# A change to a kernel

A Trainium2 kernel in Tile. Each change is traced through the code before it is run; then its result is given, and at the end why.

## The inputs

From the reference program:

~~~python
D_MODEL = 2048
BATCH = 1
SEQ = 512
DEPTH = 1
PLE_DIM = 256
RW_HEADS = 16
RW_HEAD_DIM = 64
RW_WIDTH = RW_HEADS * RW_HEAD_DIM
DECAY_LORA = 64
AAA_LORA = 64
FOX_HEADS = 16
FOX_HEAD_DIM = 64
FOX_WIDTH = FOX_HEADS * FOX_HEAD_DIM
Q_BLOCK = 128
NORM_EPS = 1e-6
GN_EPS = 64e-5
RW_COLS = 4 * RW_WIDTH + DECAY_LORA + AAA_LORA
FOX_COLS = 4 * FOX_WIDTH + FOX_HEADS
GATE_COLS = 2 * D_MODEL
N_IN = RW_COLS + FOX_COLS + GATE_COLS
kernel_name = 'hybrid_rwkv7_fox_gated_merge'
_first_inputs = setup_inputs
_narrow_inputs = setup_inputs
~~~

The reference program's inputs, by name, type and shape:

~~~text
x: float32 [1, 512, 2048]
p: float32 [1, 1, 512, 256]
norm_g: float32 [1, 2048]
w_in: float32 [1, 2048, 12432]
rw_shift_mu: float32 [1, 4224]
rw_w0: float32 [1, 1024]
rw_w_lora_up: float32 [1, 64, 1024]
rw_a0: float32 [1, 1024]
rw_a_lora_up: float32 [1, 64, 1024]
rw_k_k: float32 [1, 1024]
rw_k_a: float32 [1, 1024]
rw_r_k: float32 [1, 16, 64]
rw_ln_g: float32 [1, 1024]
rw_ln_b: float32 [1, 1024]
fox_b_f: float32 [1, 16]
w_up_rwkv: float32 [1, 1024, 2048]
w_up_fox: float32 [1, 1024, 2048]
w_out: float32 [1, 2048, 2048]
ple_proj: float32 [1, 256, 2048]
ple_gate_w: float32 [1, 2048, 2048]
ple_norm_g: float32 [1, 2048]
final_norm_g: float32 [2048]
~~~

## The kernel

This version passes the check below. Parts that the changes do not touch are left out, as marked.

~~~python
import math
from contextlib import ExitStack
import numpy as np
import concourse.bass as bass
import concourse.tile as tile
from concourse import mybir
from concourse.masks import make_identity
F32 = mybir.dt.float32
F32R = mybir.dt.float32r
AF = mybir.ActivationFunctionType
ALU = mybir.AluOpType
AX = mybir.AxisListType
PSUM = bass.MemoryType.PSUM
DRAM = bass.MemoryType.DRAM
P = 128
T = 512
D = 2048
KT = D // P
NPAIR = 8
NC = 8
C0 = math.exp(-0.5)
NORM_EPS = 1e-6
GN_EPS = 64e-5
NEG = -3.0e38
EARLY = 6
PC_NG, PC_PNG, PC_FNG = 0, 16, 32
PC_MU = 48
PC_W0, PC_A0, PC_KK, PC_KA, PC_RK = 81, 89, 97, 105, 113
PC_LNG, PC_LNB = 121, 137
PC_BF = 153
PC_N = 154
LAT = 1.0
class Tensor:
    def __init__(self, eng):
        self.eng, self.t = eng, 0.0
    def matmul(self, out, lhsT, rhs, start, stop):
        m, n = lhsT.free_size(), rhs.free_size()
        self.eng.matmul(out, lhsT, rhs, start=start, stop=stop)
        if rhs.dtype == F32R:
            self.t += max(m / 1.2, n / 2.4) + 3
        else:
            self.t += max(2 * m / 1.2, 4 * n / 2.4) + 6
    def transpose(self, out, in_, ident):
        self.eng.transpose(out, in_, ident)
        self.t += 110
class Streams:
    WAIT = "wait"
    def __init__(self, pe):
        self.pe, self.live = pe, []
    def spawn(self, gen):
        self.live.append([self.pe.t, gen])
    def drive(self, main):
        waiting = False
        while True:
# ... lines 55 to 65 left out
            try:
                waiting = next(main) == self.WAIT
            except StopIteration:
                break
        assert not self.live
def build(tc, a, out, dbg=None):
    nc = tc.nc
    ctx = ExitStack()
    dbg = dbg or {}
    v, s, g, dma = nc.vector, nc.scalar, nc.gpsimd, nc.sync
    pe = Tensor(nc.tensor)
    const = ctx.enter_context(tc.tile_pool(name="const", bufs=1))
    wp = ctx.enter_context(tc.tile_pool(name="wp", bufs=3))
    dr = ctx.enter_context(tc.tile_pool(name="dr", bufs=2, space=DRAM))
    act = ctx.enter_context(tc.tile_pool(name="act", bufs=32))
    psm = ctx.enter_context(tc.tile_pool(name="psm", bufs=2, space=PSUM))
    slabs = []
    AHEAD = 4
    made = [0]
    def plan(src, n, nk=KT, slab=8):
        ids = []
        for c in range(0, nk, slab):
            k = min(slab, nk - c)
            raw = [src[n, :, c * P : (c + k) * P], None]
            for j in range(0, k, 4):
                ids.append(len(slabs))
                slabs.append([raw, j, min(4, k - j), None])
        return ids
    def piece(i):
        while made[0] <= min(i + min(AHEAD, 1 + i), len(slabs) - 1):
            one = slabs[made[0]]
            raw, j, k, _ = one
            if raw[1] is None:
                w = raw[0].free_size()
                raw[1] = wp.tile([P, 1024], F32, tag="raw", bufs=2, name=f"raw{made[0]}")
                dma.dma_start(raw[1][:, :w], raw[0])
            n = k * P
            src = raw[1][:, j * P : j * P + n]
            hi = wp.tile([P, 512], F32R, tag="hi", bufs=5, name=f"hi{made[0]}")
            lo = wp.tile([P, 512], F32R, tag="lo", bufs=5, name=f"lo{made[0]}")
            s.copy(hi[:, :n], src)
            v.tensor_tensor(lo[:, :n], src, hi[:, :n].bitcast(F32), op=ALU.subtract)
            one[3] = (hi, lo)
            made[0] += 1
        return slabs[i][3]
    def step(ps, w, x, start, stop):
        pe.matmul(ps, w[0], x[0], start=start, stop=False)
        pe.matmul(ps, w[0], x[1], start=False, stop=False)
        pe.matmul(ps, w[1], x[0], start=False, stop=stop)
    def product(ps, ids, xs):
        n = len(xs)
        for kt in range(n):
            hi, lo = piece(ids[kt // 4])
            k = slice((kt % 4) * P, (kt % 4 + 1) * P)
            step(ps, (hi[:, k], lo[:, k]), xs[kt], kt == 0, kt == n - 1)
            yield
    def psmain(name):
        return psm.tile([P, T], F32, tag="main", name=name)
    w_lora, w_rw, w_fx, w_gate, w_up, w_out, w_pp, w_pg = [], {}, {}, {}, {}, [], [], []
    def lay_plan():
        first, second = plan(a["w_lora"], 0, slab=4), plan(a["w_mix"], 0, slab=4)
        slabs[:] = [slabs[i] for pair in zip(first, second) for i in pair]
        w_lora.extend(range(0, 8, 2))
        w_rw[0, 0] = range(1, 8, 2)
        for p in range(NPAIR):
            for i in range(4):
                if (p, i) != (0, 0):
                    w_rw[p, i] = plan(a["w_mix"], 8 * p + i)
            for i in range(4):
                w_fx[p, i] = plan(a["w_mix"], 8 * p + 4 + i)
        for n in range(KT + EARLY):
            if n < KT:
                w_gate[0, n] = plan(a["w_gate"], n)
            if n >= EARLY:
                w_up[0, n - EARLY] = plan(a["w_up_rw"], n - EARLY, 8)
        for n in range(KT):
            w_gate[1, n] = plan(a["w_gate"], KT + n)
            w_up[1, n] = plan(a["w_up_fox"], n, 8)
        for n in range(KT):
            w_out.append(plan(a["w_out"], n))
        for n in range(KT):
            if n % 4 == 0:
                w_pp.append(plan(a["w_pp"], n // 4, 8))
            w_pg.append(plan(a["w_pg"], n))
    lay_plan()
    pc = const.tile([P, PC_N], F32, name="pc")
    nc.scalar.dma_start(pc, a["pc"])
    ident = const.tile([P, P], F32, name="ident")
    make_identity(nc, ident)
    ones = const.tile([P, P], F32, name="ones")
    g.memset(ones, 1.0)
    bones = const.tile([P, P], F32, name="bones")
    g.memset(bones, 0.0)
    g.memset(bones[0:64, 0:64], 1.0)
    g.memset(bones[64:128, 64:128], 1.0)
    incl = const.tile([P, P], F32, name="incl")
    g.affine_select(out=incl, in_=ones, pattern=[[1, P]], compare_op=ALU.is_ge, fill=0.0, base=0, channel_multiplier=-1)
    sm = const.tile([P, P], F32, name="sm")
    for h in range(2):
        hs = slice(64 * h, 64 * h + 64)
        g.affine_select(out=sm[hs, 0:64], in_=ones[hs, 0:64], pattern=[[1, 64]], compare_op=ALU.is_gt, fill=0.0, base=0, channel_multiplier=-1)
        g.affine_select(out=sm[hs, 64:128], in_=ones[hs, 0:64], pattern=[[1, 64]], compare_op=ALU.is_ge, fill=0.0, base=0, channel_multiplier=-1)
    rmask = const.tile([P, NC, 64], F32, name="rmask")
    g.memset(rmask, 1.0)
    g.memset(rmask[:, :, 0:1], 0.0)
    ninit = const.tile([P, 8, 32], F32, name="ninit")
# ... lines 172 to 175 left out
    mhalf = const.tile([P, NC], F32, name="mhalf")
    g.memset(mhalf, -0.5)
    omu = const.tile([P, 33], F32, name="omu")
    v.tensor_scalar(omu, pc[:, PC_MU : PC_MU + 33], -1.0, 1.0, op0=ALU.mult, op1=ALU.add)
    hwa = const.tile([P, 16], F32, name="hwa")
    v.tensor_scalar(hwa, pc[:, PC_W0 : PC_W0 + 16], 0.5, None, op0=ALU.mult)
    omka = const.tile([P, 8], F32, name="omka")
    v.tensor_scalar(omka, pc[:, PC_KA : PC_KA + 8], -1.0, 1.0, op0=ALU.mult, op1=ALU.add)
    def rsqrt_mean(pool, ps, dst):
        m = pool.tile([P, T], F32, tag="sq", bufs=2, name="rs_m")
        y2 = pool.tile([P, T], F32, tag="sq", bufs=2, name="rs_y2")
        v.tensor_scalar(m, ps, 1.0 / D, NORM_EPS, op0=ALU.mult, op1=ALU.add)
        s.activation(dst, m, AF.Ln)
        s.activation(dst, dst, AF.Exp, scale=-0.5)
        v.tensor_tensor(y2, dst, dst, op=ALU.mult)
        v.tensor_tensor(y2, y2, m, op=ALU.mult)
        v.tensor_scalar(y2, y2, -0.5, 1.5, op0=ALU.mult, op1=ALU.add)
        v.tensor_tensor(dst, dst, y2, op=ALU.mult)
    rb = const.tile([P, T], F32, name="rb")
    la = const.tile([P, T], F32, name="la")
    lup = const.tile([P, 1024], F32, name="lup")
    cq = const.tile([P, 4, 16], F32, name="cq")
    cdr = dr.tile([16, T], F32, tag="cdr", bufs=1, name="cdr")
    ydr_rw = [dr.tile([P, T], F32, tag=f"yrw{p}", bufs=1, name=f"yrw{p}") for p in range(NPAIR)]
    ydr_fx = [dr.tile([P, T], F32, tag=f"yfx{p}", bufs=1, name=f"yfx{p}") for p in range(NPAIR)]
    sigp = ctx.enter_context(tc.tile_pool(name="sigp", bufs=2))
    mix = ExitStack()
    psx = mix.enter_context(tc.tile_pool(name="psx", bufs=1, space=PSUM))
    def shifted(pool, ps, mi, dst):
        zt = pool.tile([P, T + 1], F32, tag="zt", bufs=2, name=f"zt{mi}")
        g.memset(zt[:, 0:1], 0.0)
        v.tensor_tensor(zt[:, 1 : T + 1], ps, rb, op=ALU.mult)
        s.activation(dst, zt[:, 1 : T + 1], AF.Copy, scale=omu[:, mi : mi + 1])
        v.scalar_tensor_tensor(dst, zt[:, 0:T], pc[:, PC_MU + mi : PC_MU + mi + 1], dst, op0=ALU.mult, op1=ALU.add)
    xs = []
    small = {}
    def prelude():
        pre = ExitStack()
        xin = pre.enter_context(tc.tile_pool(name="xin", bufs=2))
        wf = xin.tile([P, 256], F32, bufs=1, name="wf")
        wfh = xin.tile([P, 256], F32R, bufs=1, name="wfh")
        wfl = xin.tile([P, 256], F32R, bufs=1, name="wfl")
# ... lines 218 to 221 left out
        acc = xin.tile([P, T], F32, bufs=1, name="acc")
        ps_l, ps_r = psmain("lora"), psmain("rw0_0")
        ps_f = psx.tile([P, T], F32, tag="A", bufs=2, name="fl")
        def load(kt):
            xt = xin.tile([P, T], F32, tag="xt", bufs=8, name=f"x{kt}")
            dma.dma_start(xt, a["xT"][kt])
            xh = act.tile([P, T], F32R, tag="b", name=f"xh{kt}")
            xl = act.tile([P, T], F32R, tag="b", name=f"xl{kt}")
# ... lines 230 to 235 left out
            else:
                sq = xin.tile([P, T], F32, tag="sq", bufs=2, name=f"sq{kt}")
                s.activation(sq, xt, AF.Square)
                g.tensor_tensor(acc, acc, sq, op=ALU.add)
        for kt in range(KT):
            while len(xs) <= min(kt + kt // 2, KT - 1):
                load(len(xs))
            if kt == 13:
                ps = psx.tile([P, T], F32, tag="A", bufs=2, name="ssq")
# ... lines 245 to 256 left out
        zf = sigp.tile([P, T], F32, tag="sg", bufs=2, name="zf")
# ... lines 258 to 261 left out
    def forget_gates():
        zf = small["zf"]
        yield 8000
        pt = psx.tile([P, 4, 16], F32, tag="A", bufs=2, name="zft")
        for i in range(4):
            pe.transpose(pt[:, i, :], zf[0:16, i * P : (i + 1) * P], ident[0:16, 0:16])
        u, e, q, w, lf = (const.tile([P, 4, 16], F32, name=f"fl_{n}") for n in "ueqwf")
        v.tensor_copy(u, pt)
        s.activation(e, u, AF.Abs)
        s.activation(e, e, AF.Exp, scale=-1.0)
        v.tensor_scalar(q, e, 2.0, None, op0=ALU.add)
        v.reciprocal(q, q)
        v.tensor_tensor(e, e, q, op=ALU.mult)
        v.tensor_tensor(q, e, e, op=ALU.mult)
        g.memset(w, 2.0 / 19)
        for n in range(17, 0, -2):
            v.tensor_tensor(w, w, q, op=ALU.mult)
            v.tensor_scalar(w, w, 2.0 / n, None, op0=ALU.add)
        v.tensor_tensor(w, w, e, op=ALU.mult)
        v.scalar_tensor_tensor(lf, u, 0.0, w, op0=ALU.min, op1=ALU.subtract)
        yield 11000
        pcq = psx.tile([P, 4, 16], F32, tag="A", bufs=2, name="pcq")
        for i in range(4):
            for j in range(i + 1):
                pe.matmul(pcq[:, i, :], incl if j == i else ones, lf[:, j, :], start=(j == 0), stop=(j == i))
        v.tensor_copy(cq, pcq)
        yield 1500
        pcr = psx.tile([16, T], F32, tag="A", bufs=2, name="pcr")
        for i in range(4):
            pe.transpose(pcr[:, i * P : (i + 1) * P], cq[:, i, :], ident)
        cr = sigp.tile([P, T], F32, tag="sg", bufs=2, name="cr")
        v.tensor_copy(cr[0:16], pcr)
        dma.dma_start(cdr, cr[0:16])
    def b2(name):
        return big.tile([P, T], F32, tag="b2", bufs=10, name=name)
    def b4(shape, name):
        return big.tile(shape, F32, tag="b4", bufs=8, name=name)
    def psa(shape, name):
        return psx.tile(shape, F32, tag="A", bufs=2, name=name)
    def c3(t):
        return t.rearrange("p (c t) -> p c t", t=64)
    def rw_mixer(p, r, k, vv, gg):
        col = lambda base: pc[:, base + p : base + p + 1]
        sg = b2(f"sg{p}")
        s.activation(sg, gg, AF.Tanh, scale=0.5)
        v.scalar_tensor_tensor(sg, sg, 1.0, gg, op0=ALU.add, op1=ALU.mult)
# ... lines 308 to 316 left out
        pw = big.tile([P, NC, 65], F32, tag="pw", bufs=1, name=f"pw{p}")
        g.memset(pw[:, :, 0:1], 1.0)
        s.activation(pw[:, :, 1:65], c3(lcs), AF.Exp, scale=-C0)
        s.activation(lcs, lcs, AF.Exp, scale=C0)
        ip = lcs
        pcs = big.tile([64, 2, NC, 1], F32, tag="pcs", bufs=2, name=f"pcs{p}")
# ... lines 323 to 326 left out
        s.activation(kr, k, AF.Copy, scale=col(PC_KK))
# ... lines 328 to 330 left out
        for c in range(NC):
            pe.matmul(pn[:, :, c], kr2[:, c * 64 : c * 64 + 64], bones[:, 0:128:64], start=True, stop=True)
        ns2 = big.tile([64, 2, NC, 1], F32, tag="ns2", bufs=2, name=f"ns2{p}")
        n2 = ns2.rearrange("p h c o -> p h (c o)")
# ... lines 335 to 344 left out
        v.tensor_tensor(bk[:, :, 0:64], c3(kr), c3(ip), op=ALU.mult)
        v.tensor_scalar(aa, aa, col(PC_KA), omka[:, p : p + 1], op0=ALU.mult, op1=ALU.add)
        v.tensor_tensor(k, k, aa, op=ALU.mult)
        v.tensor_tensor(bk[:, :, 64:128], c3(k), c3(ip), op=ALU.mult)
        v.scalar_tensor_tensor(r, r, col(PC_RK), k, op0=ALU.mult, op1=ALU.mult)
        yield 6000
        ps = psa([P, T], f"bo{p}")
        pe.matmul(ps, bones, r, start=True, stop=True)
        bv = b2(f"bv{p}")
        v.tensor_tensor(bv, ps, vv, op=ALU.mult)
        xst = b4([P, 2, NC, 64], f"xst{p}")
        xut = b4([P, 2, NC, 64], f"xut{p}")
        ps = psa([P, 4, 2, 64], f"vt{p}")
        for j in range(4):
            pe.transpose(ps[:, j], vv[:, j * P : (j + 1) * P], ident)
        for par in range(2):
            for dst in (xst, xut):
                s.copy(dst[64:128, :, par:NC:2, :].rearrange("p h j t -> p j h t"), ps[64 * par : 64 * par + 64])
        g.memset(xst[0:64, :, 0, :], 0.0)
        bkt = b4([P, NC, P], f"bkt{p}")
        for q in range(2):
            yield 1500
            ps = psa([P, 4, P], f"bkt{p}_{q}")
            for j in range(4):
                pe.transpose(ps[:, j], bk[:, 4 * q + j, :], ident)
            s.copy(bkt[:, 4 * q : 4 * q + 4, :], ps)
        ff = big.tile([P, 2, NC, P], F32, tag="ff", bufs=1, name=f"ff{p}")
        lt = b4([64, 2 * NC, 64], f"lt{p}")
        arb = b4([64, 2 * NC, 64], f"arb{p}")
        for h in range(2):
            hs = slice(64 * h, 64 * h + 64)
            s.copy(ff[0:64, h], ar[hs])
            for q in range(2):
                yield 1500
                ps = psa([P, 4, P], f"g{p}_{h}{q}")
                for j in range(4):
                    c = 4 * q + j
                    pe.matmul(ps[:, j], bk[hs, c, :], ar[hs, c, :], start=True, stop=True)
                cs = slice(8 * h + 4 * q, 8 * h + 4 * q + 4)
                v.tensor_tensor(lt[:, cs], ps[0:64, :, 0:64], ms[:, cs], op=ALU.mult)
                v.tensor_tensor(arb[:, cs], ps[0:64, :, 64:128],
# ... lines 386 to 388 left out
        ldr = dr.tile([32, 32, 32], F32, tag="ldr", name=f"ldr{p}")
        mdr = dr.tile([32, 32, 32], F32, tag="mdr", name=f"mdr{p}")
        for b in range(2):
            bs = slice(32 * b, 32 * b + 32)
            dma.dma_start(ldr[16 * b : 16 * b + 16].rearrange("c i t -> i c t"), lt[bs, :, bs])
        lr = b4([P, 32, 32], f"lr{p}")
        dma.dma_start(lr, ldr.unsqueeze(0).to_broadcast([4, 32, 32, 32]).rearrange("g q i t -> g q (i t)"))
        nn = big.tile([P, 8, 32], F32, tag="nn", bufs=1, name=f"nn{p}")
        tp = big.tile([P, 8, 32], F32, tag="tp", bufs=1, name=f"tp{p}")
        v.tensor_copy(nn, ninit)
        for j in range(31):
            m = 31 - j
            v.tensor_tensor(tp[:, :, 0:m], nn[:, :, j : j + 1].to_broadcast([P, 8, m]),
                            lr[:, j : j + 1, j + 1 : 32].to_broadcast([P, 8, m]), op=ALU.mult)
            v.tensor_tensor(nn[:, :, j + 1 : 32], nn[:, :, j + 1 : 32], tp[:, :, 0:m], op=ALU.add)
        dma.dma_start(mdr.rearrange("q (g r) t -> g q (r t)", r=8), nn.rearrange("p r t -> p (r t)"))
        mt = b4([64, 2 * NC, 64], f"mt{p}")
        g.memset(mt[32:64, :, 0:32], 0.0)
        for b in range(2):
            bs = slice(32 * b, 32 * b + 32)
            dma.dma_start(mt[bs, :, bs], mdr[16 * b : 16 * b + 16].rearrange("c i t -> i c t"))
        x3 = big.tile([64, 16, 32], F32, tag="x3", bufs=1, name=f"x3{p}")
        v.transpose(x3[0:32], mt[0:32, :, 0:32])
        yield 42000
        ps = psa([64, 16, 32], f"x3{p}")
        for i in range(16):
            pe.matmul(ps[32:64, i], lt[0:32, i, 32:64], x3[0:32, i, :], start=True, stop=True)
        s.copy(x3[32:64], ps[32:64])
        yield 1200
        ps = psa([32, 16, 32], f"x4{p}")
        for i in range(16):
            pe.matmul(ps[:, i], x3[32:64, i], mt[32:64, i, 32:64], start=True, stop=True)
        v.tensor_copy(mt[0:32, :, 32:64], ps)
        yield 1500
        py = psx.tile([P, NC, 64], F32, tag="Y", bufs=1, name=f"py{p}")
        for c in range(NC):
            pr = psx.tile([64, 2, 64], F32, tag="S", bufs=1, name=f"pr{p}_{c}")
            for h in range(2):
                pe.matmul(pr[:, h], ff[:, h, c, 0:64], xst[:, h, c, :], start=True, stop=True)
            for h in range(2):
                pe.matmul(py[64 * h : 64 * h + 64, c], ff[:, h, c, 64:128], xst[:, h, c, :], start=True, stop=False)
            rs = big.tile([64, 2, 64], F32, tag="rs", bufs=1, name=f"rs{p}_{c}")
            s.copy(rs, pr)
            yield 700
            pu = psx.tile([64, 2, 64], F32, tag="S", bufs=1, name=f"pu{p}_{c}")
            for h in range(2):
                pe.matmul(pu[:, h], mt[:, 8 * h + c, :], rs[:, h], start=True, stop=True)
            v.tensor_tensor(xut[0:64, :, c, :], pu, ns2[:, :, c, :].to_broadcast([64, 2, 64]), op=ALU.mult)
            yield 700
            for h in range(2):
                pe.matmul(py[64 * h : 64 * h + 64, c], arb[:, 8 * h + c, :], xut[0:64, h, c, :], start=False, stop=True)
            if c == NC - 1:
                break
            pS = psx.tile([64, 2, 64], F32, tag="S", bufs=1, name=f"ps{p}_{c}")
            for h in range(2):
                pe.matmul(pS[:, h], bkt[:, c, 64 * h : 64 * h + 64], xut[:, h, c, :], start=True, stop=True)
            st = big.tile([64, 2, 64], F32, tag="st", bufs=1, name=f"st{p}_{c}")
            v.tensor_tensor(st, pS, xst[0:64, :, c, :], op=ALU.add)
            v.tensor_tensor(xst[0:64, :, c + 1, :], st, pcs[:, :, c, :].to_broadcast([64, 2, 64]), op=ALU.mult)
            yield 1000
        mean = big.tile([P, NC, 1], F32, tag="mean", bufs=1, name=f"mean{p}")
        var = big.tile([P, NC], F32, tag="var", bufs=1, name=f"var{p}")
        rst = big.tile([P, NC, 1], F32, tag="rst", bufs=1, name=f"rst{p}")
        nt = big.tile([P, NC], F32, tag="nt", bufs=1, name=f"nt{p}")
        m1 = mean.rearrange("p c o -> p (c o)")
        r1 = rst.rearrange("p c o -> p (c o)")
        v.tensor_reduce(m1, py, axis=AX.X, op=ALU.add)
        v.tensor_scalar(m1, m1, 1.0 / 64, None, op0=ALU.mult)
        yc, sq = b2(f"yc{p}"), b2(f"ysq{p}")
        v.tensor_tensor(c3(yc), py, mean.to_broadcast([P, NC, 64]), op=ALU.subtract)
        s.activation(sq, yc, AF.Square)
        v.tensor_reduce(var, c3(sq), axis=AX.X, op=ALU.add)
        v.tensor_scalar(var, var, 1.0 / 64, GN_EPS, op0=ALU.mult, op1=ALU.add)
        g.tensor_tensor(r1, var, mhalf, op=ALU.pow)
        v.tensor_tensor(nt, r1, r1, op=ALU.mult)
        v.tensor_tensor(nt, nt, var, op=ALU.mult)
        v.tensor_scalar(nt, nt, -0.5, 1.5, op0=ALU.mult, op1=ALU.add)
        v.tensor_tensor(r1, r1, nt, op=ALU.mult)
        v.tensor_tensor(c3(yc), c3(yc), rst.to_broadcast([P, NC, 64]), op=ALU.mult)
        yield 8000
        ps = psa([P, 4, 2, 64], f"yt{p}")
# ... lines 470 to 479 left out
        v.scalar_tensor_tensor(yt, yt, 0.5, sg, op0=ALU.mult, op1=ALU.mult)
        dma.dma_start(ydr_rw[p], yt)
    def f2(name, bufs=None):
        return big.tile([P, T], F32, tag="f2", bufs=7, name=name)
    def psf(shape, name):
        return psx.tile(shape, F32, tag="F", bufs=1, name=name)
    def fox_mixer(p, q, k, vv, gg):
        sg = f2(f"fsg{p}")
        s.activation(sg, gg, AF.Tanh)
        v.scalar_tensor_tensor(sg, sg, 1.0, gg, op0=ALU.add, op1=ALU.mult)
        vt = f2(f"fvt{p}").rearrange("p (j d) -> p j d", d=P)
        yield 1000
        ps = psf([P, 4, P], f"fvt{p}")
# ... lines 493 to 495 left out
        po = psx.tile([P, T], F32, tag="O", bufs=1, name=f"po{p}")
        for h in range(2):
            hd = 2 * p + h
            hs = slice(64 * h, 64 * h + 64)
            cb = big.tile([P, T], F32, tag="cb", bufs=1, name=f"cb{hd}")
            dma.dma_start(cb, cdr[hd : hd + 1, :].to_broadcast([P, T]))
            yield 4000
            for i in range(4):
                n = (i + 1) * P
                dd = big.tile([P, T], F32, tag="dd", bufs=2, name=f"dd{hd}_{i}")
                g.tensor_scalar(dd[:, :n], cb[:, :n], -1.0, cq[:, i, hd : hd + 1], op0=ALU.mult, op1=ALU.add)
                g.affine_select(out=dd[:, n - P : n], in_=dd[:, n - P : n], pattern=[[-1, P]], compare_op=ALU.is_ge,
                                fill=NEG, base=0, channel_multiplier=1)
                nm = big.tile([P, 2], F32, tag="nm", bufs=4, name=f"nm{hd}_{i}")
                yield 1000
                lg = psf([P, T], f"lg{hd}_{i}")
                pe.matmul(lg[:, :n], q[hs, i * P : n], k[hs, 0:n], start=True, stop=True)
                v.tensor_tensor_reduce(dd[:, :n], lg[:, :n], dd[:, :n], -1.0, 3.4e38, op0=ALU.add, op1=ALU.min,
                                       accum_out=nm[:, 0:1])
                s.activation(dd[:, :n], dd[:, :n], AF.Exp, scale=-1.0, bias=nm[:, 0:1], accum_out=nm[:, 1:2])
                v.reciprocal(nm[:, 1:2], nm[:, 1:2])
                v.tensor_scalar(dd[:, :n], dd[:, :n], nm[:, 1:2], None, op0=ALU.mult)
                yield 2500
                ps = psf([P, 4, P], f"pT{hd}_{i}")
                for j in range(i + 1):
                    pe.transpose(ps[:, j], dd[:, j * P : (j + 1) * P], ident)
                pt = big.tile([P, 4, P], F32, tag="pt", bufs=2, name=f"pt{hd}_{i}")
                s.copy(pt[:, 0 : i + 1], ps[:, 0 : i + 1])
                yield 900
                for j in range(i + 1):
                    pe.matmul(po[hs, i * P : n], vt[:, j, hs], pt[:, j], start=(j == 0), stop=(j == i))
        y = f2(f"fy{p}")
        v.tensor_tensor(y, po, sg, op=ALU.mult)
        dma.dma_start(ydr_fx[p], y)
    def split(pool, src, name):
        hi = pool.tile([P, T], F32R, tag="b", name=f"{name}h")
        lo = pool.tile([P, T], F32R, tag="b", name=f"{name}l")
        s.copy(hi, src)
        v.tensor_tensor(lo, src, hi.bitcast(F32), op=ALU.subtract)
        return hi, lo
    def main():
        nonlocal big
        yield from prelude()
        big = mix.enter_context(tc.tile_pool(name="big", bufs=2))
        streams.spawn(forget_gates())
        for p in range(NPAIR):
            zs = []
# ... lines 543 to 553 left out
            for i in range(4):
# ... lines 555 to 561 left out
                zs.append(z)
            streams.spawn(fox_mixer(p, *zs))
        def gate(half, n, pool, tag, bufs):
            ps = psmain(f"gate{half}_{n}")
            yield from product(ps, w_gate[half, n], xs)
            sg = pool.tile([P, T], F32, tag=tag, bufs=bufs, name=f"gsg{half}_{n}")
            v.tensor_tensor(sg, ps, rb, op=ALU.mult)
            s.activation(sg, sg, AF.Sigmoid)
            sgs[half, n] = sg
        sgs, sdr = {}, []
        for n in range(EARLY):
            yield from gate(0, n, sigp, "sg", 2)
            sdr.append(dr.tile([P, T], F32, tag=f"sdr{n}", bufs=1, name=f"sdr{n}"))
            dma.dma_start(sdr[n], sgs[0, n])
        yield Streams.WAIT
        mix.close()
        if "y_rw" in dbg:
            for p in range(NPAIR):
                dma.dma_start(dbg["y_rw"][p], ydr_rw[p])
                dma.dma_start(dbg["y_fox"][p], ydr_fx[p])
        late = ctx.enter_context(tc.tile_pool(name="late", bufs=40))
        pss = ctx.enter_context(tc.tile_pool(name="pss", bufs=2, space=PSUM))
        def branch(half, ydr):
            ys = []
            for p in range(NPAIR):
                yt = late.tile([P, T], F32, tag="yin", bufs=2, name=f"yin{half}_{p}")
                dma.dma_start(yt, ydr[p])
                ys.append(split(late, yt, f"y{half}_{p}"))
            return ys
        merged = []
        ys = branch(0, ydr_rw)
        for n in range(EARLY, KT + EARLY):
            if n < KT:
                yield from gate(0, n, late, "b", 40)
            m = n - EARLY
            ps = psmain(f"up0_{m}")
            yield from product(ps, w_up[0, m], ys)
            if m < EARLY:
                sg = sigp.tile([P, T], F32, tag="sg", bufs=2, name=f"sgb{m}")
                dma.dma_start(sg, sdr[m])
            else:
                sg = sgs[0, m]
            mm = late.tile([P, T], F32, tag="b", name=f"m{m}")
            v.tensor_tensor(mm, ps, sg, op=ALU.mult)
            merged.append(mm)
        ys = branch(1, ydr_fx)
        ms = []
        for n in range(KT):
            yield from gate(1, n, sigp, "sg", 2)
            ps = psmain(f"up1_{n}")
            yield from product(ps, w_up[1, n], ys)
            sg = sgs[1, n]
            v.tensor_tensor(sg, ps, sg, op=ALU.mult)
            v.tensor_tensor(merged[n], merged[n], sg, op=ALU.add)
        if "merged" in dbg:
            for n in range(KT):
                dma.dma_start(dbg["merged"][n], merged[n])
        for n in range(KT):
            ms.append(split(act, merged[n], f"mg{n}"))
        x2d = [dr.tile([P, T], F32, tag=f"x2d{n}", bufs=1, name=f"x2d{n}") for n in range(KT)]
        acc = late.tile([P, T], F32, tag="acc", bufs=1, name="acc2")
        x3s, xg, pin = [], [], []
        def square_sum(acc, x, n):
            if n == 0:
                s.activation(acc, x, AF.Square)
                return
            sq = late.tile([P, T], F32, tag="sq", bufs=2, name=f"sq_{n}")
            s.activation(sq, x, AF.Square)
            g.tensor_tensor(acc, acc, sq, op=ALU.add)
        for n in range(KT):
            ps = psmain(f"wo{n}")
            yield from product(ps, w_out[n], ms)
            xr = late.tile([P, T], F32, tag="yin", bufs=2, name=f"xr{n}")
            dma.dma_start(xr, a["xT"][n])
            x2 = late.tile([P, T], F32, tag="b", name=f"x2_{n}")
            v.tensor_tensor(x2, ps, xr, op=ALU.add)
            gcol = pc[:, PC_PNG + n : PC_PNG + n + 1]
            hi = late.tile([P, T], F32R, tag="b", name=f"x2h{n}")
            lo = late.tile([P, T], F32R, tag="b", name=f"x2l{n}")
            s.activation(hi, x2, AF.Copy, scale=gcol)
            v.scalar_tensor_tensor(lo, x2, gcol, hi.bitcast(F32), op0=ALU.mult, op1=ALU.subtract)
            xg.append((hi, lo))
            square_sum(acc, x2, n)
            dma.dma_start(x2d[n], x2)
            if n == KT - 4:
                for i in range(2):
                    pr = late.tile([P, T], F32, tag="yin", bufs=2, name=f"pin{i}")
                    dma.dma_start(pr, a["pT"][i])
                    pin.append(split(late, pr, f"pin{i}"))
        def embedding(n):
            pp = pss.tile([P, T], F32, tag="s", name=f"pp{n}")
            hi, lo = piece(w_pp[n // 4][n % 4 // 2])
            for i in range(2):
                c = slice((n % 2 * 2 + i) * P, (n % 2 * 2 + i + 1) * P)
                step(pp, (hi[:, c], lo[:, c]), pin[i], i == 0, i == 1)
            return pp
        root = late.tile([P, 3, 4], F32, tag="root", bufs=1, name="root")
        g.memset(root, 1.0)
        rb2 = late.tile([P, T], F32, tag="rbx", bufs=1, name="rb2")
        acc3 = late.tile([P, T], F32, tag="acc3", bufs=1, name="acc3")
        pps = []
        for n in range(KT):
            x3 = act.tile([P, T], F32, tag="b", name=f"x3_{n}")
            dma.dma_start(x3, x2d[n])
            if n % 2 == 0:
                pps += [embedding(n), embedding(n + 1)]
            ps = psmain(f"pg{n}")
            yield from product(ps, w_pg[n], xg)
            if n == 0:
                pq = pss.tile([P, T], F32, tag="q", bufs=1, name="ssq2")
                pe.matmul(pq, ones, acc, start=True, stop=True)
                rsqrt_mean(late, pq, rb2)
            sg = sigp.tile([P, T], F32, tag="sg", bufs=2, name=f"psg{n}")
            v.tensor_tensor(sg, ps, rb2, op=ALU.mult)
            s.activation(sg, sg, AF.Sigmoid)
            if n == KT - 1:
                s.activation(root[:, 0, 0:1], root[:, 0, 0:1], AF.Ln)
            v.tensor_tensor(sg, pps[n], sg, op=ALU.mult)
            v.tensor_tensor(x3, x3, sg, op=ALU.add)
            if n < KT - 1:
                square_sum(acc3, x3, n)
            else:
                sq = late.tile([P, T], F32, tag="sq", bufs=2, name="sq_last")
                s.activation(sq, x3, AF.Square)
            s.activation(x3, x3, AF.Copy, scale=pc[:, PC_FNG + n : PC_FNG + n + 1])
            x3s.append(x3)
        pq = pss.tile([P, 2, 4], F32, tag="q", bufs=1, name="ssq3")
        for j, x in enumerate((acc3, sq)):
            for i in range(4):
                pe.matmul(pq[:, j, i : i + 1], x[:, i * P : (i + 1) * P], ones[:, 0:1], start=True, stop=True)
        m, r, w = root[:, 0], root[:, 1], root[:, 2]
        v.tensor_scalar(m, pq[:, 0], 1.0 / D, NORM_EPS, op0=ALU.mult, op1=ALU.add)
        v.scalar_tensor_tensor(m, pq[:, 1], 1.0 / D, m, op0=ALU.mult, op1=ALU.add)
        s.activation(r, m, AF.Ln)
        s.activation(r, r, AF.Exp, scale=-0.5)
        v.tensor_tensor(w, r, r, op=ALU.mult)
        v.tensor_tensor(w, w, m, op=ALU.mult)
        v.tensor_scalar(w, w, -0.5, 1.5, op0=ALU.mult, op1=ALU.add)
        v.tensor_tensor(r, r, w, op=ALU.mult)
        dg = late.tile([P, 4, P], F32, tag="rbx", bufs=1, name="dg")
        pb = pss.tile([P, 4, P], F32, tag="q", bufs=1, name="pb")
        for i in range(4):
            v.tensor_scalar(dg[:, i], ident, r[:, i : i + 1], None, op0=ALU.mult)
            pe.matmul(pb[:, i], ones, dg[:, i], start=True, stop=True)
        rb3 = late.tile([P, T], F32, tag="yin", bufs=2, name="rb3")
        s.copy(rb3, pb.rearrange("p i t -> p (i t)"))
        for n in range(KT):
            (g if n % 3 == 1 else v).tensor_tensor(x3s[n], x3s[n], rb3, op=ALU.mult)
            dma.dma_start(out[n], x3s[n])
        yield
    big = None
    streams = Streams(pe)
    with tc.manual_schedule(engines={mybir.EngineType.PE}):
        streams.drive(main())
    ctx.close()
def _tiles(w):
    k, n = w.shape
    return np.ascontiguousarray(w.reshape(k // P, P, n // P, P).transpose(2, 1, 0, 3)).reshape(n // P, P, k)
def _cols(x):
    return np.asarray(x).reshape(-1, P).T
def layout(i):
    f = {k: np.asarray(x) for k, x in i.items()}
# ... lines 724 to 726 left out
    for p in range(NPAIR):
        mix += [rw[:, j * 1024 + p * P : j * 1024 + (p + 1) * P] for j in range(4)]
        mix += [fx[:, j * 1024 + p * P : j * 1024 + (p + 1) * P] for j in range(4)]
    pc = np.zeros((P, PC_N), np.float32)
    def put(c, x):
        x = _cols(x)
        pc[:, c : c + x.shape[1]] = x
# ... lines 734 to 756 left out
        "w_pg": _tiles(f["ple_gate_w"][0]),
        "w_pp": _tiles(f["ple_proj"][0]).reshape(4, 4, P, 2 * P).transpose(0, 2, 1, 3).reshape(4, P, 8 * P),
    }
def kernel(**inputs):
# ... lines 761 to 764 left out
    for name, x in layout(inputs).items():
        x = np.ascontiguousarray(x)
        arrays[f"in_{name}"] = x
        aps[name] = nc.dram_tensor(f"in_{name}", x.shape, mybir.dt.from_np(x.dtype), kind="ExternalInput").ap()
    out = nc.dram_tensor("out_T", (KT, P, T), F32, kind="ExternalOutput").ap()
# ... lines 770 to 775 left out
~~~

## The check

Each version is built for the chip and then run in the instruction-level simulator with its race detector on. The run must end, and the outputs must be finite and agree with the reference within bounds. A version can fail by a data race, a semaphore race, a deadlock, NaN or inf, wrong values, a read of memory that it has not written, or a refusal by the build. The simulator fills memory that was never written with NaN and refuses most reads of bytes that still belong to an earlier tile. Tile gives a tile its slot at its first write; tiles of one tag take their slots in the order in which the code first writes them, while other ready work may be reordered; a deadlock over slots is found when the kernel is built. The race detector takes semaphore waits and drains, with what follows from them, as order. Queue order serves between TensorE's matmuls and transposes, except in the row-tile case below; on another engine it does not order a compute instruction's write after an earlier compute instruction's read, whatever the distance. It also counts as data races, when nothing orders them, two engines on one PSUM bank and 32-partition quadrant, reads included; two matmuls from different row tiles of one tiling mode into one bank and quadrant; and two Pool instructions in which different Q7 cores both read or both write the same 16 partitions, the cores being counted from each operand's start partition. A wait on an engine's compute instruction covers its earlier compute instructions. Most reads of SBUF or PSUM bytes last written under another tensor's name are refused, padding included.

## Change 1, to the kernel above

~~~diff
--- before.py
+++ after.py
@@ -22,6 +22,7 @@
 NORM_EPS = 1e-6
 GN_EPS = 64e-5
 NEG = -3.0e38
+LAST = 3
 EARLY = 6
 PC_NG, PC_PNG, PC_FNG = 0, 16, 32
 PC_MU = 48
@@ -112,8 +113,10 @@
         pe.matmul(ps, w[0], x[0], start=start, stop=False)
         pe.matmul(ps, w[0], x[1], start=False, stop=False)
         pe.matmul(ps, w[1], x[0], start=False, stop=stop)
-    def product(ps, ids, xs):
+    def product(ps, ids, xs, ts=slice(0, T)):
         n = len(xs)
+        if ts != slice(0, T):
+            xs = [(x[0][:, ts], x[1][:, ts]) for x in xs]
         for kt in range(n):
             hi, lo = piece(ids[kt // 4])
             k = slice((kt % 4) * P, (kt % 4 + 1) * P)
@@ -146,7 +149,11 @@
         for n in range(KT):
             if n % 4 == 0:
                 w_pp.append(plan(a["w_pp"], n // 4, 8))
-            w_pg.append(plan(a["w_pg"], n))
+            if n < KT - LAST:
+                w_pg.append(plan(a["w_pg"], n))
+        for half in range(2):
+            for n in range(KT - LAST, KT):
+                w_pg.append(plan(a["w_pg"], n))
     lay_plan()
     pc = const.tile([P, PC_N], F32, name="pc")
     nc.scalar.dma_start(pc, a["pc"])
@@ -279,7 +286,7 @@
             v.tensor_scalar(w, w, 2.0 / n, None, op0=ALU.add)
         v.tensor_tensor(w, w, e, op=ALU.mult)
         v.scalar_tensor_tensor(lf, u, 0.0, w, op0=ALU.min, op1=ALU.subtract)
-        yield 11000
+        yield 12000
         pcq = psx.tile([P, 4, 16], F32, tag="A", bufs=2, name="pcq")
         for i in range(4):
             for j in range(i + 1):
@@ -347,7 +354,7 @@
         v.tensor_tensor(k, k, aa, op=ALU.mult)
         v.tensor_tensor(bk[:, :, 64:128], c3(k), c3(ip), op=ALU.mult)
         v.scalar_tensor_tensor(r, r, col(PC_RK), k, op0=ALU.mult, op1=ALU.mult)
-        yield 6000
+        yield 9000
         ps = psa([P, T], f"bo{p}")
         pe.matmul(ps, bones, r, start=True, stop=True)
         bv = b2(f"bv{p}")
@@ -396,7 +403,10 @@
         nn = big.tile([P, 8, 32], F32, tag="nn", bufs=1, name=f"nn{p}")
         tp = big.tile([P, 8, 32], F32, tag="tp", bufs=1, name=f"tp{p}")
         v.tensor_copy(nn, ninit)
+        yield 12000
         for j in range(31):
+            if j % 4 == 3:
+                yield 1800
             m = 31 - j
             v.tensor_tensor(tp[:, :, 0:m], nn[:, :, j : j + 1].to_broadcast([P, 8, m]),
                             lr[:, j : j + 1, j + 1 : 32].to_broadcast([P, 8, m]), op=ALU.mult)
@@ -409,7 +419,7 @@
             dma.dma_start(mt[bs, :, bs], mdr[16 * b : 16 * b + 16].rearrange("c i t -> i c t"))
         x3 = big.tile([64, 16, 32], F32, tag="x3", bufs=1, name=f"x3{p}")
         v.transpose(x3[0:32], mt[0:32, :, 0:32])
-        yield 42000
+        yield 8500
         ps = psa([64, 16, 32], f"x3{p}")
         for i in range(16):
             pe.matmul(ps[32:64, i], lt[0:32, i, 32:64], x3[0:32, i, :], start=True, stop=True)
@@ -429,12 +439,12 @@
                 pe.matmul(py[64 * h : 64 * h + 64, c], ff[:, h, c, 64:128], xst[:, h, c, :], start=True, stop=False)
             rs = big.tile([64, 2, 64], F32, tag="rs", bufs=1, name=f"rs{p}_{c}")
             s.copy(rs, pr)
-            yield 700
+            yield 900
             pu = psx.tile([64, 2, 64], F32, tag="S", bufs=1, name=f"pu{p}_{c}")
             for h in range(2):
                 pe.matmul(pu[:, h], mt[:, 8 * h + c, :], rs[:, h], start=True, stop=True)
             v.tensor_tensor(xut[0:64, :, c, :], pu, ns2[:, :, c, :].to_broadcast([64, 2, 64]), op=ALU.mult)
-            yield 700
+            yield 900
             for h in range(2):
                 pe.matmul(py[64 * h : 64 * h + 64, c], arb[:, 8 * h + c, :], xut[0:64, h, c, :], start=False, stop=True)
             if c == NC - 1:
@@ -445,7 +455,7 @@
             st = big.tile([64, 2, 64], F32, tag="st", bufs=1, name=f"st{p}_{c}")
             v.tensor_tensor(st, pS, xst[0:64, :, c, :], op=ALU.add)
             v.tensor_tensor(xst[0:64, :, c + 1, :], st, pcs[:, :, c, :].to_broadcast([64, 2, 64]), op=ALU.mult)
-            yield 1000
+            yield 1300
         mean = big.tile([P, NC, 1], F32, tag="mean", bufs=1, name=f"mean{p}")
         var = big.tile([P, NC], F32, tag="var", bufs=1, name=f"var{p}")
         rst = big.tile([P, NC, 1], F32, tag="rst", bufs=1, name=f"rst{p}")
@@ -515,13 +525,13 @@
                 s.activation(dd[:, :n], dd[:, :n], AF.Exp, scale=-1.0, bias=nm[:, 0:1], accum_out=nm[:, 1:2])
                 v.reciprocal(nm[:, 1:2], nm[:, 1:2])
                 v.tensor_scalar(dd[:, :n], dd[:, :n], nm[:, 1:2], None, op0=ALU.mult)
-                yield 2500
+                yield 4500
                 ps = psf([P, 4, P], f"pT{hd}_{i}")
                 for j in range(i + 1):
                     pe.transpose(ps[:, j], dd[:, j * P : (j + 1) * P], ident)
                 pt = big.tile([P, 4, P], F32, tag="pt", bufs=2, name=f"pt{hd}_{i}")
                 s.copy(pt[:, 0 : i + 1], ps[:, 0 : i + 1])
-                yield 900
+                yield 1100
                 for j in range(i + 1):
                     pe.matmul(po[hs, i * P : n], vt[:, j, hs], pt[:, j], start=(j == 0), stop=(j == i))
         y = f2(f"fy{p}")
@@ -579,7 +589,7 @@
             for p in range(NPAIR):
                 dma.dma_start(dbg["y_rw"][p], ydr_rw[p])
                 dma.dma_start(dbg["y_fox"][p], ydr_fx[p])
-        late = ctx.enter_context(tc.tile_pool(name="late", bufs=40))
+        late = ctx.enter_context(tc.tile_pool(name="late", bufs=39))
         pss = ctx.enter_context(tc.tile_pool(name="pss", bufs=2, space=PSUM))
         def branch(half, ydr):
             ys = []
@@ -589,13 +599,15 @@
                 ys.append(split(late, yt, f"y{half}_{p}"))
             return ys
         merged = []
-        ys = branch(0, ydr_rw)
+        y0, y1 = branch(0, ydr_rw), None
         for n in range(EARLY, KT + EARLY):
             if n < KT:
-                yield from gate(0, n, late, "b", 40)
+                yield from gate(0, n, late, "b", 39)
             m = n - EARLY
             ps = psmain(f"up0_{m}")
-            yield from product(ps, w_up[0, m], ys)
+            yield from product(ps, w_up[0, m], y0)
+            if m == KT - 3:
+                y1 = branch(1, ydr_fx)
             if m < EARLY:
                 sg = sigp.tile([P, T], F32, tag="sg", bufs=2, name=f"sgb{m}")
                 dma.dma_start(sg, sdr[m])
@@ -604,12 +616,11 @@
             mm = late.tile([P, T], F32, tag="b", name=f"m{m}")
             v.tensor_tensor(mm, ps, sg, op=ALU.mult)
             merged.append(mm)
-        ys = branch(1, ydr_fx)
         ms = []
         for n in range(KT):
             yield from gate(1, n, sigp, "sg", 2)
             ps = psmain(f"up1_{n}")
-            yield from product(ps, w_up[1, n], ys)
+            yield from product(ps, w_up[1, n], y1)
             sg = sgs[1, n]
             v.tensor_tensor(sg, ps, sg, op=ALU.mult)
             v.tensor_tensor(merged[n], merged[n], sg, op=ALU.add)
@@ -620,7 +631,7 @@
             ms.append(split(act, merged[n], f"mg{n}"))
         x2d = [dr.tile([P, T], F32, tag=f"x2d{n}", bufs=1, name=f"x2d{n}") for n in range(KT)]
         acc = late.tile([P, T], F32, tag="acc", bufs=1, name="acc2")
-        x3s, xg, pin = [], [], []
+        xg, pin = [], []
         def square_sum(acc, x, n):
             if n == 0:
                 s.activation(acc, x, AF.Square)
@@ -649,7 +660,7 @@
                     dma.dma_start(pr, a["pT"][i])
                     pin.append(split(late, pr, f"pin{i}"))
         def embedding(n):
-            pp = pss.tile([P, T], F32, tag="s", name=f"pp{n}")
+            pp = pss.tile([P, T], F32, tag="s", bufs=5, name=f"pp{n}")
             hi, lo = piece(w_pp[n // 4][n % 4 // 2])
             for i in range(2):
                 c = slice((n % 2 * 2 + i) * P, (n % 2 * 2 + i + 1) * P)
@@ -658,57 +669,79 @@
         root = late.tile([P, 3, 4], F32, tag="root", bufs=1, name="root")
         g.memset(root, 1.0)
         rb2 = late.tile([P, T], F32, tag="rbx", bufs=1, name="rb2")
-        acc3 = late.tile([P, T], F32, tag="acc3", bufs=1, name="acc3")
-        pps = []
+        acc3 = late.tile([P, T], F32, tag="acc", bufs=1, name="acc3")
+        accs = [acc3[:, 0:256], acc3[:, 256:512]]
+        x3s, pps = [], []
         for n in range(KT):
-            x3 = act.tile([P, T], F32, tag="b", name=f"x3_{n}")
-            dma.dma_start(x3, x2d[n])
-            if n % 2 == 0:
-                pps += [embedding(n), embedding(n + 1)]
-            ps = psmain(f"pg{n}")
-            yield from product(ps, w_pg[n], xg)
+            x3s.append(act.tile([P, T], F32, tag="b", name=f"x3_{n}"))
+            dma.dma_start(x3s[n], x2d[n])
+        def square_half(h, x, n):
+            sq = accs[h]
+            if n > 0:
+                sq = late.tile([P, 256], F32, tag="sq3", bufs=3, name=f"sq3_{n}_{h}")
+            s.activation(sq, x, AF.Square)
+            if 0 < n < KT - 1:
+                g.tensor_tensor(accs[h], accs[h], sq, op=ALU.add)
+            return sq
+        def ple(n, ids, ts):
+            w = ts.stop - ts.start
+            ps = psmain(f"pg{n}_{ts.start}")
+            yield from product(ps[:, :w], ids, xg, ts)
+            sg = sigp.tile([P, T], F32, tag="sg", bufs=2, name=f"psg{n}_{ts.start}")
+            x = x3s[n][:, ts]
+            v.tensor_tensor(sg[:, :w], ps[:, :w], rb2[:, ts], op=ALU.mult)
+            s.activation(sg[:, :w], sg[:, :w], AF.Sigmoid)
+            if n == KT - 1:
+                s.activation(root[:, 0, 0:1], root[:, 0, 0:1], AF.Ln)
+            v.tensor_tensor(sg[:, :w], pps[n][:, ts], sg[:, :w], op=ALU.mult)
+            v.tensor_tensor(x, x, sg[:, :w], op=ALU.add)
+            for h in range(2):
+                if ts.start <= 256 * h < ts.stop:
+                    small["sq", h] = square_half(h, x3s[n][:, 256 * h : 256 * h + 256], n)
+            s.activation(x, x, AF.Copy, scale=pc[:, PC_FNG + n : PC_FNG + n + 1])
+        def final(h):
+            pq = pss.tile([P, 2, 2], F32, tag="q", bufs=1, name=f"ssq3{h}")
+            for j, x in enumerate((accs[h], small["sq", h])):
+                for i in range(2):
+                    pe.matmul(pq[:, j, i : i + 1], x[:, i * P : (i + 1) * P], ones[:, 0:1], start=True, stop=True)
+            m, r, w = (root[:, i, 2 * h : 2 * h + 2] for i in range(3))
+            v.tensor_scalar(m, pq[:, 0], 1.0 / D, NORM_EPS, op0=ALU.mult, op1=ALU.add)
+            v.scalar_tensor_tensor(m, pq[:, 1], 1.0 / D, m, op0=ALU.mult, op1=ALU.add)
+            s.activation(r, m, AF.Ln)
+            s.activation(r, r, AF.Exp, scale=-0.5)
+            v.tensor_tensor(w, r, r, op=ALU.mult)
+            v.tensor_tensor(w, w, m, op=ALU.mult)
+            v.tensor_scalar(w, w, -0.5, 1.5, op0=ALU.mult, op1=ALU.add)
+            v.tensor_tensor(r, r, w, op=ALU.mult)
+            dg = late.tile([P, 2, P], F32, tag="dg", bufs=1, name=f"dg{h}")
+            for i in range(2):
+                v.tensor_scalar(dg[:, i], ident, r[:, i : i + 1], None, op0=ALU.mult)
+            yield 5000
+            pb = pss.tile([P, 2, P], F32, tag="q", bufs=1, name=f"pb{h}")
+            for i in range(2):
+                pe.matmul(pb[:, i], ones, dg[:, i], start=True, stop=True)
+            rb3 = late.tile([P, T], F32, tag="yin", bufs=2, name=f"rb3{h}")[:, 0:256]
+            s.copy(rb3, pb.rearrange("p i t -> p (i t)"))
+            for n in range(KT):
+                x = x3s[n][:, 256 * h : 256 * h + 256]
+                (g if n % 3 == 1 else v).tensor_tensor(x, x, rb3, op=ALU.mult)
+                dma.dma_start(out[n, :, 256 * h : 256 * h + 256], x)
+        def last_norm(h):
+            yield 3000 if h == 0 else 0
+            yield from final(h)
+        for n in range(KT - LAST):
+            if n % 4 == 0:
+                pps += [embedding(n + i) for i in range(4)]
+            yield from ple(n, w_pg[n], slice(0, T))
             if n == 0:
                 pq = pss.tile([P, T], F32, tag="q", bufs=1, name="ssq2")
                 pe.matmul(pq, ones, acc, start=True, stop=True)
                 rsqrt_mean(late, pq, rb2)
-            sg = sigp.tile([P, T], F32, tag="sg", bufs=2, name=f"psg{n}")
-            v.tensor_tensor(sg, ps, rb2, op=ALU.mult)
-            s.activation(sg, sg, AF.Sigmoid)
-            if n == KT - 1:
-                s.activation(root[:, 0, 0:1], root[:, 0, 0:1], AF.Ln)
-            v.tensor_tensor(sg, pps[n], sg, op=ALU.mult)
-            v.tensor_tensor(x3, x3, sg, op=ALU.add)
-            if n < KT - 1:
-                square_sum(acc3, x3, n)
-            else:
-                sq = late.tile([P, T], F32, tag="sq", bufs=2, name="sq_last")
-                s.activation(sq, x3, AF.Square)
-            s.activation(x3, x3, AF.Copy, scale=pc[:, PC_FNG + n : PC_FNG + n + 1])
-            x3s.append(x3)
-        pq = pss.tile([P, 2, 4], F32, tag="q", bufs=1, name="ssq3")
-        for j, x in enumerate((acc3, sq)):
-            for i in range(4):
-                pe.matmul(pq[:, j, i : i + 1], x[:, i * P : (i + 1) * P], ones[:, 0:1], start=True, stop=True)
-        m, r, w = root[:, 0], root[:, 1], root[:, 2]
-        v.tensor_scalar(m, pq[:, 0], 1.0 / D, NORM_EPS, op0=ALU.mult, op1=ALU.add)
-        v.scalar_tensor_tensor(m, pq[:, 1], 1.0 / D, m, op0=ALU.mult, op1=ALU.add)
-        s.activation(r, m, AF.Ln)
-        s.activation(r, r, AF.Exp, scale=-0.5)
-        v.tensor_tensor(w, r, r, op=ALU.mult)
-        v.tensor_tensor(w, w, m, op=ALU.mult)
-        v.tensor_scalar(w, w, -0.5, 1.5, op0=ALU.mult, op1=ALU.add)
-        v.tensor_tensor(r, r, w, op=ALU.mult)
-        dg = late.tile([P, 4, P], F32, tag="rbx", bufs=1, name="dg")
-        pb = pss.tile([P, 4, P], F32, tag="q", bufs=1, name="pb")
-        for i in range(4):
-            v.tensor_scalar(dg[:, i], ident, r[:, i : i + 1], None, op0=ALU.mult)
-            pe.matmul(pb[:, i], ones, dg[:, i], start=True, stop=True)
-        rb3 = late.tile([P, T], F32, tag="yin", bufs=2, name="rb3")
-        s.copy(rb3, pb.rearrange("p i t -> p (i t)"))
-        for n in range(KT):
-            (g if n % 3 == 1 else v).tensor_tensor(x3s[n], x3s[n], rb3, op=ALU.mult)
-            dma.dma_start(out[n], x3s[n])
-        yield
+        for h in range(2):
+            for i in range(LAST):
+                yield from ple(KT - LAST + i, w_pg[KT - LAST + h * LAST + i], slice(256 * h, 256 * h + 256))
+            streams.spawn(last_norm(h))
+        yield Streams.WAIT
     big = None
     streams = Streams(pe)
     with tc.manual_schedule(engines={mybir.EngineType.PE}):
~~~

### Trace

1. The diff in order.
- `LAST = 3` is new.
- `product` takes a column slice `ts`.
- `lay_plan` plans `w_pg` for n<13, then 13..15 twice.
- The yields in `forget_gates`, `rw_mixer` and `fox_mixer` change, and the 31-trip loop gains yields.
- Pool `late` goes from 40 to 39 buffers, and `gate(0, n, late, "b", 39)` follows.
- `branch(1, ydr_fx)` moves into the up0 loop at `m == KT - 3`.
- PSUM tag `s` goes to 5 buffers.
- `acc3` moves to tag `acc`.
- All `x3` loads come first.
- `ple`, `square_half`, `final` and `last_norm` replace the inline tail.
- The ssq2 reduction and `rsqrt_mean` now follow `ple(0)`.

2. `product`. The full slice leaves `xs` unchanged. A half gives `xg` slices [P,256] into `ps[:, :256]`, so the matmul shapes match. `piece(ids[kt // 4])` is unaffected. Legal.

3. `lay_plan`. `w_pg` has 13 entries, then 13..18. Uses: n<13 directly, then `w_pg[KT - LAST + h * LAST + i]` gives 13,14,15 and 16,17,18, the weights of n=13,14,15 each time. `w_pp` is appended at n=0,4,8,12, each before `w_pg` of that n. Consumption is embeddings for four n (pieces 0 and 1 of that `w_pp`), then `w_pg`. The plan order and the use order agree.

4. Yields. Only the interleaving of PE work between generators moves. The new ones in the `j` loop hold no PSUM tile across them. At `yield 12000` `nn` has been written and `tp` is untouched. The one-buffer tags `nn`, `tp` and `ff` would matter only if two rw mixers ran together; part of the driver is left out. Nothing printed turns these into a fault.

5. PSUM after `mix.close()`: `main` 2 + `s` 5 + `q` 1 = 8 banks of 2 KiB, exactly full. Embedding slots: pp0..3 take 0..3, pp4 slot 4, pp5 slot 0, and so on. pp7 needs pp2 released, which happens in `ple(2)`, before the embeddings at n=4. At n=12, pp15 needs pp10 released; that also lies earlier. No cycle in tag `s`.

6. Tag `b` of `late`: can y1 be allocated at m=13? KT - 3 = 13, so n = 19 and the gates are over. Live `b` tiles when `branch(1, ydr_fx)` starts:
- y0: 8 pairs, hi and lo, 16 tiles. Every one is still read by `product(ps, w_up[0, 14], y0)` and `product(ps, w_up[0, 15], y0)`.
- `merged` 0..12: 13 tiles, read in the up1 loop.
- gate tiles 13, 14, 15: 3 tiles, written at n=13..15 and read by mm13, mm14, mm15.

That is 32 of 39, so 7 are free. The branch writes 16. Tiles 1..7 fit; the eighth, the lo of pair 3, waits for a release.

7. What can release a slot? Gate tile 13 goes with `v.tensor_tensor(mm, ps, sg, ...)` for m=13, but that writes `mm13`, itself a tag `b` tile whose first write comes after all 16 y1 tiles in the code. Tiles of one tag are first written in code order, so mm13 cannot overtake. The y1 tiles already placed are first read at up1_0, later still. `merged` waits for up1 as well.

8. Could PE free y0 by running ahead? Its order is fixed: up0_13, up0_14, up0_15. `main` has two banks. up0_13 holds bank X until mm13 reads it. up0_14 takes Y, released by mm12, and runs. up0_15 needs X, hence mm13. y0's tiles are released only by the steps of up0_15. Not even y0[0] can go, since `kt = 0` of up0_15 cannot write its bank.

The cycle is: y1 tile 8 needs a y0 or gate slot; y0 needs up0_15; up0_15 needs bank X; X needs mm13; mm13 needs a `b` slot behind y1. Nothing printed breaks it. In the earlier version the branch came after mm15, when up0_15 had already been able to run, so y0's 16 slots came free.

9. Remaining late `b` use: 32 xg tiles plus 4 pin tiles leave 3 for `x2`. Enough, as each `x2` goes after its store and readers.

10. rb2: who writes it before the first read? `ple(0)` runs `v.tensor_tensor(sg[:, :w], ps[:, :w], rb2[:, ts], ...)`. `rsqrt_mean(late, pq, rb2)` follows `yield from ple(n, ...)` in the loop body. The generator finishes first, so the code reads rb2 before anything has written it. Tag `rbx` has no other tile now. This is a second certain fault: a read of a tile with no written bytes and no slot yet. It lies later in the program than step 6.

11. acc3 shares the single slot of `acc`. acc3's first write (Square in `ple(0)`) precedes `pe.matmul(pq, ones, acc, ...)` in code. It has to wait for acc's last reader, and that matmul needs only acc and bank `q`, so there is no cycle from this pair alone.

12. Tail. `accs[h]` is written at n=0 by Square and added to by Pool for 0<n<15. For n=15 `sq` stays alone in `small["sq", h]`, tag `sq3`. At h=0 the range test `ts.start <= 256 * h < ts.stop` picks half 0 only, as intended; the full slice picks both. `final` uses pq and pb in turn on bank `q`, each [P,2,·] and within 2 KiB. `root` columns `2*h:2*h+2` have been set by the memset; the dummy Ln on root[:,0,0:1] writes ln(1)=0, and at h=1 touches column 0 only, whose m was used already. GpSimd touches only SBUF there, as the Trainium skill's PSUM page demands. `rb3` uses `yin`, whose earlier readers are done.

13. `late` space: one `b` tile (2 KiB) and the old acc3 (2 KiB) go; sq3 3 KiB and dg 1 KiB come. Net zero per partition.

14. Weighing. Two faults hold on every schedule. The slot cycle in tag `b` at m=13 is met first in program order, and is one the build finds while scheduling. The unwritten rb2 at `ple(0)` comes later; it would be first only if the builder objects while the code is being traced, which the printed lines do not show. The forecast is a deadlock over slots at build, with the unwritten read as the rival.

Verdict before the run: it deadlocks (chance of passing: 3 in 100).

### Result

The version deadlocked.

~~~text
DeadlockException: Deadlock detected!
Tile y1_3l_11645 (needed by I-11647, InstTensorTensor from kernel.py::544) is waiting for a slot of tag 'b' of pool 'late' (bufs=39); all of that tag's slots are held by gsg0_13_11220, gsg0_14_11329, gsg0_15_11438, m0_10485, m10_11513, m11_11550, m12_11587, m1_10596, m2_10707, m3_10818, m4_10929, m5_11040, m6_11149, m7_11258, m8_11367, m9_11476, y0_0h_10330, y0_0l_10331, y0_1h_10336, y0_1l_10337, y0_2h_10342, y0_2l_10343, y0_3h_10348, y0_3l_10349, y0_4h_10354, y0_4l_10355, y0_5h_10360, y0_5l_10361, y0_6h_10366, y0_6l_10367, y0_7h_10372, y0_7l_10373, y1_0h_11626, y1_0l_11627, y1_1h_11632, y1_1l [cut]
Tile yin1_5_11654 (needed by I-11655, InstDMACopy from kernel.py::598) is waiting for a slot of tag 'yin' of pool 'late' (bufs=2); all of that tag's slots are held by yin1_3_11642, yin1_4_11648.
Tile up0_15_11711 (needed by I-11718, InstMatmult from kernel.py::39) is waiting for a slot of tag 'main' of pool 'psm' (bufs=2); all of that tag's slots are held by up0_13_11589, up0_14_11674.
Tile raw362_11783 (needed by I-11784, InstDMACopy from kernel.py::102) is waiting for a slot of tag 'raw' of pool 'wp' (bufs=2); all of that tag's slots are held by raw358_11712, raw360_11749.
Tile hi359_11730 (needed by I-11732, InstTensorCopy from kernel.py::107) is waiting for a slot of tag 'hi' of pool 'wp' (bufs=5); all of that tag's slots are held by hi354_11592, hi355_11608, hi356_11677, hi357_11693, hi358_11714.
If the tiles on a line above must be live at the same time, raise bufs= for their tag or give some of them another tag.
  line 803, in kernel: with tile.TileContext(nc) as tc:
~~~

## Trying a fix

Steps 6 to 8 found it: y1_3l is the eighth y1 tile, behind 32 others in tag 'b' (39), and up0_15 waits for up0_13's bank in 'main'. The branch must follow mm13. Step 10's unwritten rb2 also needs ssq2 before its first read.

~~~diff
--- before.py
+++ after.py
@@ -607,5 +607,5 @@
             ps = psmain(f"up0_{m}")
             yield from product(ps, w_up[0, m], y0)
-            if m == KT - 3:
+            if m == KT - 1:
                 y1 = branch(1, ydr_fx)
             if m < EARLY:
@@ -688,4 +688,8 @@
             ps = psmain(f"pg{n}_{ts.start}")
             yield from product(ps[:, :w], ids, xg, ts)
+            if n == 0:
+                pq = pss.tile([P, T], F32, tag="q", bufs=1, name="ssq2")
+                pe.matmul(pq, ones, acc, start=True, stop=True)
+                rsqrt_mean(late, pq, rb2)
             sg = sigp.tile([P, T], F32, tag="sg", bufs=2, name=f"psg{n}_{ts.start}")
             x = x3s[n][:, ts]
@@ -734,8 +738,4 @@
                 pps += [embedding(n + i) for i in range(4)]
             yield from ple(n, w_pg[n], slice(0, T))
-            if n == 0:
-                pq = pss.tile([P, T], F32, tag="q", bufs=1, name="ssq2")
-                pe.matmul(pq, ones, acc, start=True, stop=True)
-                rsqrt_mean(late, pq, rb2)
         for h in range(2):
             for i in range(LAST):
~~~

At m = 15 the live tiles are 16 y0, 15 merged and one gate, again 32, but mm13 is already written, so up0_15 gets its bank and frees y0 for y1. The branch still precedes mm15. With ssq2 inside `ple`, rb2 is written before its read, and acc is read before acc3 takes its slot. The remaining risk is a race or ordering fault in the interleaved mixers or the split tail; the recount finds none. Chance of passing: 85 in 100.

The patched version passed the check.

The run confirms that both edits together pass; the patched version was not run on a chip. The slot cycle is cured for the check. Neither hunk was tested alone. "The branch must follow mm13" is too strong: the message also offers raising `bufs=`. The patch gives up two iterations of the early `branch`. By the code, `m == KT - 2` would also follow `m13`; it was not run.

## Why change 1 failed

The deciding rule is that tiles of one tag are first written in the order of the code, while other ready work may be reordered; the check states it. In the original kernel `ys = branch(1, ydr_fx)` stood after the loop, so every `mm` write that frees a `main` bank for an `up0` product came before the `y1` tiles.

On a chip. The build stops while the instructions are being ordered, so no program exists and nothing reaches a chip.

The trace in hindsight. Steps 6 to 8 decided it, and their argument holds. One detail of step 7 is false: a placed `y1` `hi` tile is first read by the subtraction in `split`, not at up1_0. Its last read is still in the up1 loop, so it frees no slot earlier.

Step 14 left open whether the `rb2` read of step 10 would be refused during tracing. It was not reported before the scheduler stopped. The patched version removes that read before write by putting `rsqrt_mean` into `ple` ahead of it. With the deadlock cured and `rb2` left, the outcome is not run.

Step 4 is also false in saying that only the interleaving of PE work moves. The generators emit the instructions of the other engines too, and the new yields of the `j` loop stand between VectorE instructions, so the order of those against other generators can move as well.

Step 4's remark on two mixers and step 12's "whose m was used already" depend on the partly unseen `drive`.

To carry over. When a prefetch is moved up into a loop, count the live tiles of its tag at that point. If it needs more slots than are free, check whether the last reader of the old tiles depends, through PSUM banks too, on a later tile of the same tag.
